# A change to a kernel

A Trainium2 kernel in raw Bass. Each change is traced through the code before it is run; then its result is given, and at the end why.

## The inputs

From the reference program:

~~~python
D_MODEL = 1024
BATCH = 1
SEQ = 256
DEPTH = 1
HEAD_DIM = 64
FOX_HEADS = 8
NSA_HEADS = 8
NSA_GROUPS = 2
NSA_HPG = NSA_HEADS // NSA_GROUPS
BRANCH_WIDTH = 512
N_BRANCH = 2
N_NSA_BRANCH = 3
ROPE_DIM = HEAD_DIM // 4
ROPE_THETA = 500000.0
Q_BLOCK = 128
CMP_LEN = 32
CMP_STRIDE = 16
CMP_HIDDEN = 2 * HEAD_DIM
SLC_LEN = 64
SLC_TOP = 16
WINDOW = 512
FORGET_BIAS_INIT = 4.0
FORCED_SCORE = 1e9
NEG_INF = -1e30
PEER_HEADS = 8
N_KEYS = 128
N_EXPERTS = N_KEYS * N_KEYS
PEER_QDIM = 256
PEER_TOPK = 16
PEER_CHUNK = 128
RMS_EPS = 1e-6
KV_WIDTH = NSA_GROUPS * HEAD_DIM
IN_SPLITS = (BRANCH_WIDTH, BRANCH_WIDTH, BRANCH_WIDTH, FOX_HEADS, BRANCH_WIDTH,
             KV_WIDTH, KV_WIDTH, KV_WIDTH, KV_WIDTH, KV_WIDTH, KV_WIDTH,
             NSA_HEADS * N_NSA_BRANCH, N_BRANCH * D_MODEL)
D_IN = sum(IN_SPLITS)
DELTA_HEAD_DIM = 128
DELTA_WIDTH = D_MODEL // 2
N_DELTA_HEADS = DELTA_WIDTH // DELTA_HEAD_DIM
SHORT_CONV = 5
CHUNK = 64
POOL_WINDOWS = (2, 4, 8, 16)
def setup_inputs(seed=0):
    out = dict(first_inputs(seed))
    for name, value in second_inputs(seed + 1).items():
        if name != "x":
            out[name + "_2"] = value
    return out
def setup_inputs(seed=0):
    import zlib
    import numpy as np
    out = dict(_drawn_inputs(seed))
    spreads = {}
    factors = {'norm_mix': 4.918,
     'fox_f_bias': 16.986,
     'nsa_cmp_pos': 7.747,
     'norm_ffn': 17.191,
     'norm_mix_w_2': 3.113,
     'head_norm_w_2': 5.809,
     'pool_scale_2': 4.03,
     'norm_ffn_w_2': 4.252,
     'norm_final_w_2': 8.081}
    for name, (base, spread) in spreads.items():
        noise = np.random.default_rng([zlib.crc32(name.encode()), seed]).standard_normal(out[name].shape)
        drawn = base * np.exp(spread * noise) if base else spread * noise
        out[name] = __import__('jax').numpy.asarray(drawn.astype(out[name].dtype))
    for name, factor in factors.items():
        out[name] = (out[name] * factor).astype(out[name].dtype)
    return out
~~~

## The kernel

This version passes the check below. Parts that the changes do not touch are left out, as marked.

~~~python
import concourse.bass as bass
from concourse import mybir
from contextlib import ExitStack
F32 = mybir.dt.float32
F32R = mybir.dt.float32r
U32 = mybir.dt.uint32
ALU = mybir.AluOpType
ACT = mybir.ActivationFunctionType
AX = mybir.AxisListType
P = 128
D = 1024
KB = D // P
S = 256
NT = S // P
HW = 1024
PW = 2048
BANK = 512
# ... lines 18 to 20 left out
TOPK = 16
NKEYS = 128
NEXP, CAP = 16, 32
EPS = 1e-6
# ... lines 25 to 28 left out
    def __init__(self, eng, sem, n=0):
        self.eng, self.sem, self.n = eng, sem, n
# ... lines 31 to 58 left out
def build_kernel(nc, A, out):
    ctx = ExitStack()
    with ctx:
        def sb(stack, name, shape, dt=F32):
            return stack.enter_context(nc.sbuf_tensor(name, shape, dt))
        stage_sems = []
        def lasting_sem(name):
            return ctx.enter_context(nc.semaphore(name))
        def sem(name):
            stage_sems.append(nc.alloc_semaphore(name))
            return stage_sems[-1]
# ... lines 70 to 74 left out
        ident = sb(ctx, "ident", [P, P])
# ... lines 76 to 78 left out
        ps = ctx.enter_context(nc.psum_tensor("ps", [P, 8, BANK], F32))
# ... lines 80 to 91 left out
        def link(eng, name, s):
            old = links.get(name)
            links[name] = Link(eng, s, old.n if old else 0)
            return links[name]
        class T:
            pass
        T.nc, T.A, T.ctx, T.sb, T.sem, T.link, T.ps = nc, A, ctx, sb, sem, link, ps
        T.chain_act, T.chain_dve = chain_act, chain_dve
        T.ident, T.h, T.gains, T.ss = ident, h, gains, ss
        T.out, T.arena = out, arena
        T.ring1_tile = ring1_tile
        T.ring1, T.ring2_sems, T.ring3_sems = ring1, ring2_sems, ring3_sems
        def stream1(g):
            return A["stream1"][g]
        T.stream1 = stream1
        def stream2(g):
            return A["stream2"][g]
        T.stream2 = stream2
        x_loaded = sem("x_loaded")
        with nc.Block() as block:
# ... lines 112 to 117 left out
            def _(act):
                act.dma_start(gains[:, :, :], A["gains"]).then_inc(consts_loaded, 16)
                act.dma_start(ident[:, :], A["ident"]).then_inc(consts_loaded, 16)
                act.wait_ge(consts_loaded, 32)
                act.wait_ge(x_loaded, 16)
        T.hT, T.conv_w, T.ab_w = hT, conv_w, ab_w
        T.ring2 = Ring([arena[:, i * PW:(i + 1) * PW] for i in range(RING2)], *ring2_sems)
        second = Carve(arena[:, RING2 * PW:])
        T.utok, T.pool_m, T.qkv = second(2, NT, 256), second(NT, 4, S), second(12, S)
        T.z = arena[:, 14 * PW:14 * PW + DHEADS * S].rearrange("p (h s) -> p h s", h=DHEADS)
        T.split_stack = ExitStack()
# ... lines 129 to 136 left out
    T.parts = r("h_parts", (2, KB, S))
    T.w_parts = r("w_parts", (2, 2, HW))
def front(T, name, gain, ring, g0, groups, small, refill, xs=None, late_gates=None):
    nc, ps, hT, h, ss = T.nc, T.ps, T.hT, T.h, T.ss
    sem = T.sem
    squares_done, mean_done, root_done, scaled = (sem(f"{name}_{s}") for s in ("squares", "mean", "root", "scaled"))
# ... lines 143 to 148 left out
    stack = ExitStack()
    if xs is None:
        xs = T.sb(stack, f"{name}_xs", [P, NT, D])
    def pieces_of(eng, body):
        done = 0
# ... lines 154 to 167 left out
    with nc.Block() as block:
# ... lines 169 to 172 left out
        def _(act):
# ... lines 174 to 176 left out
            nc.scalar.activation(ss[:, 2:4], ss[:, 2:4], ACT.Sqrt).then_inc(root_done, 1)
# ... lines 178 to 185 left out
            for b in range(TB):
                act.wait_ge(bank_ready, b + 1)
                for kk in range(2):
                    k = 2 * b + kk
                    nc.scalar.activation(hT[:, k, :], ps[:, b, kk * S:(kk + 1) * S], ACT.Copy,
                                         scale=T.gains[:, gain, k:k + 1]).then_inc(bank_free, 1)
# ... lines 192 to 214 left out
        def _(dve):
            link = T.link(dve, "dve", T.chain_dve)
            dve.wait_ge(squares_done, NT)
            nc.vector.tensor_scalar(ss[:, 2:4], ss[:, 0:2], 1.0 / D, EPS, ALU.mult, ALU.add).then_inc(mean_done, 1)
# ... lines 219 to 226 left out
            if n_split:
                split_low(0, 0)
                split_low(1, 0)
                for b in range(TB):
                    dve.wait_ge(h_high, b + 1)
                    two = slice(2 * b, 2 * b + 2)
# ... lines 233 to 298 left out
def mixer1(T):
    nc, A, ps, sem = T.nc, T.A, T.ps, T.sem
    stack = ExitStack()
    sb = lambda name, shape: T.sb(stack, name, shape)
    h, hT, ident, ring = T.h, T.hT, T.ident, T.ring1
# ... lines 304 to 326 left out
    def small(pe, done):
# ... lines 328 to 334 left out
        last.then_inc(done, 1)
    gate_high, gate_low, gate_done, gate_kept = [sem(f"merge_{n}") for n in ("high", "low", "done", "kept")]
# ... lines 337 to 377 left out
    def gate_keep(act, pair):
        act.wait_ge(gate_done, 2 * pair + 2)
        at = MERGE + 2 * pair
        nc.scalar.activation(proj[:, at:at + 2, :].rearrange("p b s -> p (b s)"), ps[:, 7, :], ACT.Copy).then_inc(gate_kept, 1)
    def gate_keep_late(dve, pair):
        dve.wait_ge(gate_done, 2 * pair + 2)
        at = MERGE + 2 * pair
        nc.vector.tensor_copy(proj[:, at:at + 2, :].rearrange("p b s -> p (b s)"), ps[:, 7, :]).then_inc(gate_kept, 1)
    with nc.Block() as block:
# ... lines 387 to 454 left out
        def _(act):
# ... lines 456 to 461 left out
            nc.scalar.activation(ft[:, 2, :], ft[:, 2, :], ACT.Ln, bias=1.0).then_inc(fe_ready, 1)
# ... lines 463 to 477 left out
        def _(dve):
            link = T.link(dve, "dve", T.chain_dve)
            nc.vector.memset(kb[:, :, :, NCMP:], 0.0).then_inc(kb_ready, 1)
            for j in range(2):
                tok = proj[:, KC + j, :].rearrange("p (a b) -> p a b", b=16)
                for lh in range(2):
                    nc.vector.tensor_tensor(
# ... lines 485 to 487 left out
                        ALU.add).then_inc(kb_ready, 1)
            nc.vector.tensor_scalar(ft[:, 0, :], ps[:, 4, 0:S], fbias[:, 0:1], None, ALU.add).then_inc(fz_ready, 1)
# ... lines 490 to 520 left out
FOX, CMP, SLC, WIN = range(4)
def attention(T, stack, proj, vtok, gates, clog, kcmp, vcmp, causal, mask_cmp, sel8,
              gate_split_high, gate_split_low, gate_unit, gate_keep, gate_keep_late):
    nc, A, ps, sem = T.nc, T.A, T.ps, T.sem
# ... lines 525 to 544 left out
    with nc.Block() as block:
# ... lines 546 to 554 left out
        def _(pe):
# ... lines 556 to 558 left out
            def score(n):
# ... lines 560 to 564 left out
                for hp in range(2):
                    pair = 2 * hg + hp
# ... lines 567 to 592 left out
            def values(n):
# ... lines 594 to 597 left out
                done = sum(1 for u in units[:n] if u[2] in (FOX, WIN))
                if first and done:
                    pe.wait_ge(out_sb, done)
# ... lines 601 to 614 left out
        def _(dve):
            link = T.link(dve, "dve", T.chain_dve)
            def mask_max(n):
# ... lines 618 to 627 left out
                nc.vector.tensor_tensor(quad(x), sc(n)[:, :, :, 0:w],
                                        m.unsqueeze(1).unsqueeze(1).broadcast_to([P, 2, 2, w]), ALU.add).then_inc(masked, 1)
# ... lines 630 to 632 left out
            def normalise(n):
# ... lines 634 to 645 left out
                nc.vector.tensor_tensor(x, x, stat[:, n % LB, 3, :].unsqueeze(2).broadcast_to([P, 4, w]), ALU.mult).then_inc(p_ready, 1)
# ... lines 647 to 689 left out
    T.yT, T.proj = yT, proj
def merge_and_peer(T):
    nc, A, ps, sem, ring = T.nc, T.A, T.ps, T.sem, T.ring1
    h, hT, ident = T.h, T.hT, T.ident
    arena, yT, proj = T.arena, T.yT, T.proj
    stack = ExitStack()
# ... lines 696 to 706 left out
    DIAGS, WQ = 8, 2 * HEADS
# ... lines 708 to 711 left out
    diag = carve(DIAGS, P)
# ... lines 713 to 715 left out
    ab, abf, i12 = carve(2, TOPK).bitcast(U32), carve(2, TOPK), carve(2, TOPK)
# ... lines 717 to 746 left out
    uses, turn, before = {}, [], []
# ... lines 748 to 759 left out
    dot_done, gelu_done, coef_ready, diag_ready, slot_free, peer_res = (sem(n) for n in (
# ... lines 761 to 774 left out
    f_high, f_low, f_done, f_kept = (sem(f"mix2_{n}") for n in ("high", "low", "done", "kept"))
# ... lines 776 to 781 left out
    with nc.Block() as block:
# ... lines 783 to 832 left out
        def _(pe):
# ... lines 834 to 912 left out
            def picks(j):
                for n in range(G * j, G * j + G):
                    t, first, last_pick = n // (PICKS // NT), n % (PICKS // NT) == 0, (n + 1) % (PICKS // NT) == 0
                    pe.wait_ge(diag_ready, n + 1)
# ... lines 917 to 996 left out
        def _(act):
# ... lines 998 to 1001 left out
            def squares(t, b):
                act.wait_ge(res_done, 2 * t + b + 1)
                cols = slice(b * BANK, (b + 1) * BANK)
                nc.scalar.activation(xs[:, t, cols], h[:, t, cols], ACT.Square,
                                     accum_out=ssq[:, 2 * t + b:2 * t + b + 1]).then_inc(squares_done, 1)
            def root(t):
                act.wait_ge(mean_done, t + 1)
                nc.scalar.activation(ssq[:, 8 + t:9 + t], ssq[:, 6 + t:7 + t], ACT.Sqrt).then_inc(root_done, 1)
            def evacuate(t):
                act.wait_ge(bank_ready, 2 * t + 1)
                for k in range(4):
                    nc.scalar.activation(hT[:, k, tok(t)], ps[:, 2 * t, k * P:(k + 1) * P], ACT.Copy,
                                         scale=T.gains[:, 1, k:k + 1]).then_inc(h_act, 1)
# ... lines 1015 to 1048 left out
            def second_root(t):
                act.wait_ge(fin_mean, t + 1)
                nc.scalar.activation(fss[:, t, 6:8], fss[:, t, 4:6], ACT.Sqrt).then_inc(fin_root, 1)
            def second_evacuate(t):
                act.wait_ge(fin_bank, 2 * t + 1)
                for k in range(4):
                    nc.scalar.activation(hT[:, k, tok(t)], ps[:, 4 * t, k * P:(k + 1) * P], ACT.Copy,
                                         scale=T.gains[:, 2, k:k + 1]).then_inc(fin_act, 1)
# ... lines 1057 to 1066 left out
            def coefficients(i):
# ... lines 1068 to 1072 left out
                for n in range(n0, n0 + size):
                    if n >= DIAGS:
                        act.wait_ge(slot_free, n - DIAGS + 1)
                    nc.scalar.activation(diag[:, n % DIAGS, :], ident[:, :], ACT.Copy,
                                         scale=coef[:, u % 2, n % TOPK:n % TOPK + 1]).then_inc(diag_ready, 1)
# ... lines 1078 to 1163 left out
            nc.scalar.activation(h[:, 1, :], gained[1], ACT.Copy, scale=fss[:, 1, 8:9]).then_inc(fin_row, 1)
# ... lines 1165 to 1172 left out
        def _(dve):
            link = T.link(dve, "dve", T.chain_dve)
            for c in range(4):
# ... lines 1176 to 1182 left out
                nc.vector.tensor_tensor(merged[:, 2 * c:2 * c + 2, :].rearrange("p b s -> p (b s)"),
                                        mt[:, c % 2, 0, :], mt[:, c % 2, 1, :], ALU.add).then_inc(merge_ready, 1)
            def residual(t, b):
# ... lines 1186 to 1190 left out
                nc.vector.tensor_tensor(x, x, ps[:, 4 + 2 * t + b, :], ALU.add).then_inc(res_done, 1)
            def mean(t):
# ... lines 1193 to 1195 left out
                nc.vector.scalar_tensor_tensor(ssq[:, 6 + t:7 + t], ssq[:, 2 * t + 1:2 * t + 2], 1.0 / D, ssq[:, 4 + t:5 + t],
                                               ALU.mult, ALU.add).then_inc(mean_done, 1)
            def scale(t):
# ... lines 1199 to 1237 left out
            def pairs(u):
# ... lines 1239 to 1243 left out
                flat = cand[:, :, :].rearrange("p i j -> p (i j)")
# ... lines 1245 to 1254 left out
            def experts_of(u):
# ... lines 1256 to 1260 left out
                nc.vector.scalar_tensor_tensor(idx[:, u % 3, :], i12[:, 0, :], float(NKEYS), i12[:, 1, :],
                                               ALU.mult, ALU.add).then_inc(idx_ready, 1)
            def dots(i):
                j, n0, size = groups[i]
                for n in range(n0, n0 + size):
                    u, k = n // TOPK, n % TOPK
                    dve.wait_ge(landed[place_of(n)], 16 * turn[n])
                    nc.vector.tensor_tensor_reduce(slot(n)[:, 0:D], slot(n)[:, 0:D], xrow(j // (QUADS // NT)), 1.0, 0.0,
                                                   ALU.mult, ALU.add, act_in[:, u % 2, k:k + 1]).then_inc(dot_done, 1)
# ... lines 1270 to 1278 left out
            def second_scale(t):
                dve.wait_ge(fin_root, t + 1)
                nc.vector.reciprocal(fss[:, t, 8:10], fss[:, t, 6:8]).then_inc(fin_inv, 1)
# ... lines 1282 to 1333 left out
            for j in range(1, QUADS):
                for n, i in enumerate(of_quad(j)):
# ... lines 1336 to 1343 left out
                    if n == 0 and j == QUADS // NT + 1:
                        dve.wait_ge(slot_free, FIRST)
                        nc.vector.tensor_tensor(h[:, 0, :], h[:, 0, :], ps[:, 4:6, :].rearrange("p b d -> p (b d)"), ALU.add).then_inc(fin_h, 1)
# ... lines 1347 to 1350 left out
                    if n == 0 and j == QUADS // NT + 4:
# ... lines 1352 to 1355 left out
                        nc.vector.scalar_tensor_tensor(fss[:, 0, 5:6], fss[:, 0, 4:5], EPS, fss[:, 0, 2:3], ALU.mult, ALU.add).then_inc(fin_mean, 1)
# ... lines 1357 to 1369 left out
            for b in range(2):
# ... lines 1371 to 1375 left out
                nc.vector.tensor_tensor(h[:, 1, cols], h[:, 1, cols], ps[:, 6 + b, :], ALU.add).then_inc(fin_h, 1)
# ... lines 1377 to 1386 left out
            link(nc.vector.scalar_tensor_tensor(fss[:, 1, 4:5], fss[:, 1, 1:2], 1.0 / D, fss[:, 1, 0:1], ALU.mult, ALU.add))
            link(nc.vector.scalar_tensor_tensor(fss[:, 1, 2:3], fss[:, 1, 4:5], EPS, fss[:, 1, 2:3], ALU.mult, ALU.add))
            nc.vector.scalar_tensor_tensor(fss[:, 1, 5:6], fss[:, 1, 3:4], 1.0 / D, fss[:, 1, 2:3], ALU.mult, ALU.add).then_inc(fin_mean, 1)
# ... lines 1390 to 1397 left out
class ExpertRing:
# ... lines 1399 to 1406 left out
    def arrived(self, eng, i, pair=0):
        eng.wait_ge(self.loaded[i % RING3], 16 * (i // RING3 + 1) + pair * (16 * PAIR // RING3))
DHEADS, DK, CH = 4, 128, 64
NU = NT * 2 * DHEADS
# ... lines 1411 to 1414 left out
def second_block(T):
    nc, A, ps, sem = T.nc, T.A, T.ps, T.sem
    h, hT, ident = T.h, T.hT, T.ident
    ring = T.ring2
    high = T.arena[:, RING2 * PW:]
    T.expert_ring = ExpertRing(T.arena, *T.ring3_sems)
    stack = ExitStack()
    sb = lambda name, *shape: T.sb(stack, name, [P, *shape])
    utok, pool_m, qkv, z = T.utok, T.pool_m, T.qkv, T.z
    more = Carve(high[:, 8192:])
    vT = more(DHEADS, S)
    more(NT, D)
    dp = more(4, S)
    more(DHEADS, S)
    oT = more(KB, S)
# ... lines 1430 to 1432 left out
    ones = sb("ones", P)
# ... lines 1434 to 1436 left out
    head_norm = sb("head_norm", 1)
    a_log = sb("a_log", 8)
    dt_bias = sb("dt_bias", 8)
    tok2 = sb("tok2", 2, NT, DHEADS, P)
    loads = [(pool_m, "pool_m"), (masks[:, :, :, :], "masks"), (inc[:, :, :], "inc"), (inc_own[:, :, :], "inc_own"),
             (decay_mask[:, :, :], "decay_mask"), (eye_own[:, :], "eye_own"), (same_chunk[:, :], "same_chunk"), (ones[:, :], "ones"),
             (pool_w[:, :, :], "pool_w"),
             (pool_scale[:, :], "pool_scale"), (head_norm[:, :], "head_norm"), (a_log[:, :], "a_log"),
             (dt_bias[:, :], "dt_bias")]
    c2 = sem("second_consts")
# ... lines 1447 to 1462 stand in the diff
        def _(sync):
            for dst, name in loads:
                sync.dma_start(dst, A[name]).then_inc(c2, 16)
        @block.scalar
        def _(act):
            link = T.link(act, "act", T.chain_act)
            for b in range(12):
                nc.scalar.activation(part(b // 4)[:, b % 4, :], qkv[:, b, :], ACT.Copy, scale=conv_w[:, b, 2:3]).then_inc(centre, 1)
            act.wait_ge(ab_ps, 1)
            ab = ps[:, 4, 0:32].rearrange("p (t d c h) -> p t d c h", t=NT, d=2, c=2)
            nc.scalar.activation(abr[:, 0, :, :, :], ab[:, :, :, 0, :], ACT.Copy).then_inc(a_in, 1)
            nc.scalar.activation(beta, ab[:, :, :, 1, :], ACT.Sigmoid).then_inc(ab_in, 1)
            for i in range(2):
                act.wait_ge(conv_done, i + 1)
                nc.scalar.activation(part(i), part(i), ACT.Silu).then_inc(silu_done, 1)
# ... lines 1478 to 1488 stand in the diff
            act.wait_ge(c2, 16 * len(loads))
            link(nc.scalar.activation(abr[:, 1, :, :, :], abr[:, 0, :, :, :], ACT.Abs))
            link(nc.scalar.activation(abr[:, 1, :, :, :], abr[:, 1, :, :, :], ACT.Exp, scale=-1.0))
            nc.scalar.activation(a_log[:, :], a_log[:, :], ACT.Exp).then_inc(al_exp, 1)
            nc.scalar.activation(abr[:, 1, :, :, :], abr[:, 1, :, :, :], ACT.Ln, bias=1.0).then_inc(g_exp, 1)
            for b in range(2):
                act.wait_ge(kv_ps, b + 1)
                nc.scalar.activation(tok2[:, 0, b, :, :], ps[:, 4 + b, :].rearrange("p (h d) -> p h d", h=DHEADS), ACT.Copy)
# ... lines 1497 to 1499 left out
            act.wait_ge(conv_done, 3)
            nc.scalar.activation(part(2), part(2), ACT.Silu).then_inc(v_silu, 1)
            act.wait_ge(pool2_ps, 1)
            for i in range(4):
                nc.scalar.activation(oT[:, 4 + i, :], ps[:, 2 + i // 2, (i % 2) * S:(i % 2 + 1) * S], ACT.Copy, scale=pool_scale[:, i:i + 1])
        @block.vector
        def _(dve):
            link = T.link(dve, "dve", T.chain_dve)
            def convolve(i, blocks, done):
                for tap in (0, 1, 3, 4):
                    off = tap - 2
                    lo, hi = max(0, -off), min(S, S - off)
                    for b in blocks:
                        y = part(i)[:, b % 4, lo:hi]
                        last = nc.vector.scalar_tensor_tensor(y, qkv[:, b, lo + off:hi + off], conv_w[:, b, tap:tap + 1], y,
                                                              ALU.mult, ALU.add)
                    if tap < 4 or not done:
# ... lines 1517 to 1524 stand in the diff
            dve.wait_ge(a_in, 1)
            dve.wait_ge(c2, 16 * len(loads))
            dtb = dt_bias[:, :].rearrange("p (d h) -> p d h", d=2).unsqueeze(1).broadcast_to([P, NT, 2, DHEADS])
            nc.vector.tensor_tensor(abr[:, 0, :, :, :], abr[:, 0, :, :, :], dtb, ALU.add).then_inc(g_in, 1)
            flat = qkT.rearrange("p c h s -> p (c h) s")
# ... lines 1530 to 1545 stand in the diff
            link(nc.vector.scalar_tensor_tensor(abr[:, 2, :, :, :], abr[:, 0, :, :, :], 0.0, abr[:, 1, :, :, :], ALU.max, ALU.add))
            dve.wait_ge(al_exp, 1)
            alb = a_log[:, :].rearrange("p (d h) -> p d h", d=2).unsqueeze(1).broadcast_to([P, NT, 2, DHEADS])
            nc.vector.scalar_tensor_tensor(g_, abr[:, 2, :, :, :], -1.0, alb, ALU.mult, ALU.mult)
            for b in range(2):
                dve.wait_ge(kv_ps, 3 + b)
                nc.vector.tensor_copy(tok2[:, 1, b, :, :], ps[:, 6 + b, :].rearrange("p (h d) -> p h d", h=DHEADS))
        @block.tensor
        def _(pe):
            for t in range(NT):
                for k in range(KB):
                    last = nc.tensor.matmul(ps[:, 4, t * 16:(t + 1) * 16], hT[:, k, t * P:(t + 1) * P], ab_w[:, k, :],
                                            start=(k == 0), stop=(k == KB - 1))
            last.then_inc(ab_ps, 1)
            def token_input(n, t):
                w = ring.piece(8 + n).rearrange("p (k c) -> p k c", k=KB)
                for k in range(KB):
                    last = nc.tensor.matmul(ps[:, 2 + n, t * S:(t + 1) * S], hT[:, k, t * P:(t + 1) * P], w[:, k, :],
# ... lines 1564 to 1584 stand in the diff
                                            pool_m[:, t, i, :], start=(t == 0), stop=(t == NT - 1))
                last.then_inc(pool_ps, 1)
            pe.wait_ge(ab_in, 1)
            pe.wait_ge(kv_ready, 4)
            for b in range(2):
                for hd in range(DHEADS):
                    last = nc.tensor.transpose(ps[:, 4 + b, hd * P:(hd + 1) * P], qkT[:, 1, hd, b * P:(b + 1) * P], ident[:, :])
                last.then_inc(kv_ps, 1)
            pe.wait_ge(pool_sb, 1)
# ... lines 1594 to 1596 left out
            pe.wait_ge(v_silu, 1)
            for b in range(2):
                for hd in range(DHEADS):
                    last = nc.tensor.transpose(ps[:, 6 + b, hd * P:(hd + 1) * P], vT[:, hd, b * P:(b + 1) * P], ident[:, :])
                last.then_inc(kv_ps, 1)
    delta(T, stack, z, oT, masks, inc, inc_own, decay_mask, eye_own, same_chunk, ones, head_norm, tok2, qkT, beta, g_)
def delta(T, stack, z, oT, masks, inc, inc_own, decay_mask, eye_own, same_chunk, ones, head_norm, tok2, qkT, beta, g_):
    nc, A, ps, sem = T.nc, T.A, T.ps, T.sem
    h, ident, ring = T.h, T.ident, T.ring2
    low_c = Carve(T.low[:, :])
    high_c = Carve(T.arena[:, RING2 * PW:])
    kb_, vb, kdec, qdec = (low_c(NU, P) for _ in range(4))
    by_unit = lambda: high_c(2, NT, DHEADS, CH)
    at, qkm, x_, xT = (by_unit() for _ in range(4))
    eg_at = high_c.at
    eg = high_c(2, 2, NT, DHEADS * CH)
    src = Carve(T.low[:, :])
    g_src, b_src = src(2, NT, DHEADS, CH), src(2, NT, DHEADS, CH)
    scal = T.sb(stack, "scal", [P, 6, NU])
    egl = T.sb(stack, "egl", [P, NT, 2, 2, DHEADS])
    grp = lambda x, b: x[:, 4 * b:4 * b + 4, :]
    own = lambda x, b: x[:, b % 2, b // 2, :, :]
    bank4 = lambda b: ps[:, b, :].rearrange("p (h c) -> p h c", h=DHEADS)
    bank_own = lambda b: ps[:, b, 0:DHEADS * CH].rearrange("p (h c) -> p h c", h=DHEADS)
    halves = [slice(0, CH), slice(CH, P)]
# ... lines 1622 to 1627 left out
    with nc.Block() as block:
        @block.vector
        def _(dve):
            link = T.link(dve, "dve", T.chain_dve)
            full = [P, NT, DHEADS, CH]
            for d in range(2):
                nc.vector.tensor_tensor(g_src[:, d, :, :, :], g_[:, :, d, :].unsqueeze(3).broadcast_to(full),
                                        inc_own[:, d, :].unsqueeze(1).unsqueeze(1).broadcast_to(full), ALU.mult).then_inc(src_ready, 1)
# ... lines 1636 to 1638 left out
            for d in range(2):
                nc.vector.tensor_tensor(b_src[:, d, :, :, :], beta[:, :, d, :].unsqueeze(3).broadcast_to(full),
                                        eye_own[:, :].unsqueeze(1).unsqueeze(1).broadcast_to(full), ALU.mult).then_inc(src_ready, 1)
            cum = scal[:, 0, :].rearrange("p (t d h) -> p t d h", t=NT, d=2)
            for d in range(2):
# ... lines 1644 to 1647 left out
                nc.vector.scalar_tensor_tensor(rows, rows, 0.0, decay_mask[:, d, :].unsqueeze(1).broadcast_to([P, NT * DHEADS, CH]),
                                               ALU.min, ALU.add).then_inc(d2_in, 1)
# ... lines 1650 to 1688 left out
        def _(pe):
# ... lines 1690 to 1697 left out
            for d in range(2):
                for ch, rows in enumerate(halves):
                    nc.tensor.matmul(ps[:, 2 * ch + d, :], ones[rows, :], side(g_src, d)[rows], start=True, stop=True).then_inc(row_ps, 1)
# ... lines 1701 to 1719 left out
    with nc.Block() as block:
# ... lines 1721 to 1780 left out
        def _(dve):
            eye = eye_own[:, :].unsqueeze(1).broadcast_to([P, 4, CH])
            for n in range(STEPS):
# ... lines 1784 to 1794 left out
                    nc.vector.tensor_tensor(own(xT, b), own(xT, b), bank_own(3 + 2 * (n % 2)), ALU.subtract).then_inc(x_done, 1)
                if 8 <= n < 16:
                    g = n % 4
                    dst, src, by = ((kb_, tok2[:, 0], scal[:, 3, :]), (vb, tok2[:, 1], all_units(beta)))[n // 4 - 2]
                    nc.vector.tensor_tensor(grp(dst, g), src[:, g // 2, :, :],
                                            by[:, 4 * g:4 * g + 4].unsqueeze(2).broadcast_to([P, 4, P]), ALU.mult)
    later = Carve(T.arena[:, RING2 * PW + eg_at:])
    wT, u_ = later(NU, P), later(NU, P)
    by_side = lambda x: x.rearrange("p (d q) c -> p d q c", d=2)
# ... lines 1804 to 1814 stand in the diff
        t, lo = c // 2, CH * (c % 2)
        return c, (2 * t + d) * 4, slice(lo, lo + CH), t, c % 2
    with nc.Block() as block:
        @block.tensor
        def _(pe):
            for b in range(4):
                for q in range(4):
                    u = 4 * b + q
                    for ch, rows in enumerate(halves):
                        last = nc.tensor.matmul(ps[:, 3 * (b % 2) + ch, q * CH:(q + 1) * CH], kb_[rows, u, :], own(xT, b)[rows, q, :],
                                                start=True, stop=True)
                last.then_inc(wu_ps, 1)
# ... lines 1827 to 1831 left out
                last.then_inc(wu_ps, 1)
                if b >= 1:
                    pe.wait_ge(w_sb, b)
                    pe.wait_ge(u_sb, b)
            pe.wait_ge(w_sb, 4)
            def outputs(st, d):
                c, u0, cols, t, half = place(st, d)
                n = 2 * st + d
                if n >= 2:
                    pe.wait_ge(o_sb, n - 1)
# ... lines 1842 to 1846 left out
                last.then_inc(o_ps, 1)
            for st in range(4):
                if st:
                    for d in range(2):
                        c, u0, cols, t, half = place(st, d)
                        pe.wait_ge(s_sb, 2 * (st - 1) + d + 1)
# ... lines 1853 to 1855 left out
                        last.then_inc(v_ps, 1)
                    outputs(st - 1, 1)
                for d in range(2 if st < 3 else 0):
                    c, u0, cols, t, half = place(st, d)
                    pe.wait_ge(v_sb, 2 * st + d + 1)
                    for q in range(4):
                        last = nc.tensor.matmul(ps[:, 6 + d, q * P:(q + 1) * P], kdec[cols, u0 + q, :], vnew[st % 2][cols, d, q, :],
                                                start=True, stop=True)
                    last.then_inc(s_ps, 1)
                pe.wait_ge(v_sb, 2 * st + 1)
# ... lines 1866 to 1882 stand in the diff
                for n, d, c, u0, cols, t, half in both:
                    if st:
                        dve.wait_ge(v_ps, n - 1)
                        if st >= 2:
                            dve.wait_ge(o_ps, n - 3)
                        nc.vector.tensor_tensor(vnew[st % 2][cols, d, :, :], u_[cols, u0:u0 + 4, :], bank4(2 + d)[cols],
                                                ALU.subtract).then_inc(v_sb, 1)
                    else:
                        nc.vector.tensor_copy(vnew[0][cols, d, :, :], u_[cols, u0:u0 + 4, :]).then_inc(v_sb, 1)
                for n, d, c, u0, cols, t, half in both:
                    if st == 3:
                        continue
                    dve.wait_ge(s_ps, n + 1)
                    if st == 0:
                        nc.vector.tensor_copy(state[1][:, d, :, :], bank4(6 + d)).then_inc(s_sb, 1)
                    else:
                        dve.wait_ge(s_sb, n - 1)
                        for q in range(4):
                            last = nc.vector.scalar_tensor_tensor(state[st + 1][:, d, q, :], state[st][:, d, q, :],
# ... lines 1902 to 1919 stand in the diff
                act.wait_ge(wu_ps, 2 * b + 1)
                both = ps[:, 3 * (b % 2):3 * (b % 2) + 2, 0:DHEADS * CH].rearrange("p a (h c) -> p h a c", h=DHEADS)
                nc.scalar.activation(grp(wT, b).rearrange("p h (a c) -> p h a c", a=2), both, ACT.Copy).then_inc(w_sb, 1)
            for n, (st, d) in enumerate(steps):
                c, u0, cols, t, half = place(st, d)
# ... lines 1925 to 1934 stand in the diff
        def _(sync):
            for i in range(RING2):
                sync.wait_ge(ring.used, G2_EXP - RING2 + i + 1)
                sync.dma_start(T.expert_ring.piece(i), A["experts_in"][0, i // KB, i % KB]).then_inc(T.expert_ring.loaded[i], 16)
        @block.tensor
        def _(pe):
            for c in range(4):
                ring.arrived(pe, G2_OUT + c)
                w = ring.piece(G2_OUT + c).rearrange("p (k c) -> p k c", k=KB)
                for t in range(NT):
                    for k in range(KB):
                        last = nc.tensor.matmul(ps[:, c, t * S:(t + 1) * S], oT[:, k, t * P:(t + 1) * P], w[:, k, :],
# ... lines 1947 to 1949 left out
        def _(dve):
            for c in range(4):
                dve.wait_ge(ring.used, G2_OUT + c + 1)
                x = h[:, :, 256 * c:256 * (c + 1)]
                nc.vector.tensor_tensor(x, x, ps[:, c, :].rearrange("p (t c) -> p t c", t=NT), ALU.add).then_inc(res2, 1)
    stack.close()
    experts(T)
def experts(T):
    nc, A, ps, sem = T.nc, T.A, T.ps, T.sem
    h, hT, ident, ring = T.h, T.hT, T.ident, T.expert_ring
    expert_stack = ExitStack()
    low2 = T.sb(expert_stack, "low2", [P, 3 * PW])
    low_c, over_xs, over_hT = Carve(low2), Carve(low2), Carve(hT[:, :, :].rearrange("p k s -> p (k s)"))
    xs = low_c(NT, D)
    xg = low_c(KB, NEXP * CAP)
# ... lines 1965 to 1967 left out
    yb, sg, hh = over_xs(D), over_xs(BANK), over_xs(BANK)
    hidT = over_hT(4, P)
    stack = ExitStack()
    sb = lambda name, *shape: T.sb(stack, name, [P, *shape])
    router_w, ones, iota_s, tokid = sb("router_w", KB, NEXP), sb("ones2", P), sb("iota_s", S), sb("tokid", NT)
# ... lines 1973 to 1976 left out
    diag = T.sb(stack, "diag", [NEXP, NEXP, CAP])
# ... lines 1978 to 1980 left out
    loads = [(router_w[:, :, :], "router_w"), (ones[:, :], "ones"), (iota_s[:, :], "iota_s"), (tokid[:, :], "tokid")]
# ... lines 1982 to 1987 left out
    def small(pe, done):
# ... lines 1989 to 1993 left out
        last.then_inc(done, 1)
    front(T, "ec", 3, T.ring2, G2_EXP, [], small, refill, xs=xs)
    ex_sub, ex_exp, ex_p, pt_ps, pt_sb, rep_ready, cols_ps, bc_ps, oh_ready, xg_ps, xg_sb = (sem(f"ec_{n}") for n in (
        "sub", "exp", "p", "pt_ps", "pt_sb", "rep", "cols_ps", "bc_ps", "oh", "xg_ps", "xg_sb"))
    xe_ready, xs_high, xs_low = sem("ec_xe"), sem("ec_xs_high"), sem("ec_xs_low")
    with nc.Block() as block:
        @block.vector
        def _(dve):
# ... lines 2002 to 2004 left out
            nc.vector.tensor_tensor(probs[:, :, :], lgt, st[:, 0, :].unsqueeze(2).broadcast_to([P, NT, NEXP]), ALU.subtract).then_inc(ex_sub, 1)
# ... lines 2006 to 2008 left out
            nc.vector.tensor_tensor(probs[:, :, :], probs[:, :, :], st[:, 2, :].unsqueeze(2).broadcast_to([P, NT, NEXP]), ALU.mult).then_inc(ex_p, 1)
# ... lines 2010 to 2012 left out
            for r in range(CAP // 8):
                eight = slice(8 * r, 8 * r + 8)
# ... lines 2015 to 2022 left out
            nc.vector.tensor_tensor(diag[:, :, :], place_f[:, :].unsqueeze(1).broadcast_to([NEXP, NEXP, CAP]),
                                    ident[0:NEXP, 0:NEXP].unsqueeze(2).broadcast_to([NEXP, NEXP, CAP]), ALU.mult).then_inc(rep_ready, 1)
            dve.wait_ge(cols_ps, 1)
            nc.vector.tensor_copy(cols[:, :, :], ps[:, 6, 0:2 * NEXP].rearrange("p (a e) -> p a e", a=2))
            dve.wait_ge(bc_ps, 1)
# ... lines 2028 to 2032 left out
        def _(act):
# ... lines 2034 to 2036 left out
            for k in range(KB):
                act.wait_ge(xg_ps, k + 1)
                nc.scalar.activation(xg[:, k, :], ps[:, k % 4, :], ACT.Copy, scale=T.gains[:, 3, k:k + 1]).then_inc(xg_sb, 1)
# ... lines 2040 to 2044 left out
        def _(pe):
# ... lines 2046 to 2053 left out
            nc.tensor.matmul(ps[:, 7, :], ones[0:NEXP, :], diag[:, :, :].rearrange("p e s -> p (e s)"), start=True, stop=True).then_inc(bc_ps, 1)
# ... lines 2055 to 2073 left out
    with nc.Block() as block:
        @block.sync
        def _(sync):
            def load(q, pair):
                r = q % PER
                e = pair * 2 + q // PER
                sync.wait_ge(ring.used, pair * PAIR + (q - RING3 + 1))
# ... lines 2081 to 2138 left out
        def _(act):
            with act.Fori(0, NEXP) as e:
# ... lines 2141 to 2144 left out
                for half in range(2):
                    act.wait_ge(ring.used, used(2 * KB + 4 * (half + 1), e))
                    nc.scalar.activation(yb[:, half * BANK:(half + 1) * BANK], ps[:, 6 + half, :], ACT.Copy).then_inc(y_ready, 1)
# ... lines 2148 to 2156 left out
            nc.scalar.activation(ss[:, 2:4], ss[:, 2:4], ACT.Sqrt).then_inc(o_root, 1)
            act.wait_ge(o_gained, 2)
            act.wait_ge(o_recip, 1)
            nc.scalar.activation(h[:, 1, :], gained, ACT.Copy, scale=ss[:, 3:4]).then_inc(o_normed[1], 1)
        @block.vector
        def _(dve):
# ... lines 2163 to 2174 left out
            for half in range(2):
                for t in range(NT):
                    cols_h = slice(half * BANK, (half + 1) * BANK)
                    dve.wait_ge(out_ps, 2 * half + t + 1)
                    nc.vector.tensor_tensor(h[:, t, cols_h], h[:, t, cols_h], ps[:, 2 * t + half, :], ALU.add).then_inc(h_ready, 1)
            dve.wait_ge(o_squares, 4)
            link(nc.vector.tensor_tensor(ss[:, 0:2], ssq[:, 0:2], ssq[:, 2:4], ALU.add))
            nc.vector.tensor_scalar(ss[:, 2:4], ss[:, 0:2], 1.0 / D, EPS, ALU.mult, ALU.add).then_inc(o_mean, 1)
            dve.wait_ge(o_root, 1)
            nc.vector.reciprocal(ss[:, 2:4], ss[:, 2:4]).then_inc(o_recip, 1)
# ... lines 2185 to 2196 left out
def host_arrays(inputs):
# ... lines 2198 to 2268 left out
    for lev in range(LEVELS):
        b = 1 << lev
        pair = i[:, None] // (2 * b) == i[None, :] // (2 * b)
# ... lines 2272 to 2296 left out
        return np.stack([cos, sin], axis=1)
# ... lines 2298 to 2328 left out
~~~

## The check

Each version is built for the chip and then run in the instruction-level simulator with its race detector on. The run must end, and the outputs must be finite and agree with the reference within bounds. A version can fail by a data race, a semaphore race, a deadlock, NaN or inf, wrong values, a read of memory that it has not written, or a refusal by the build. The simulator fills memory that was never written with NaN and refuses most reads of bytes that still belong to an earlier tile.

## Change 1, to the kernel above

~~~diff
--- before.py
+++ after.py
@@ -1447,16 +1447,17 @@
     T.low = T.sb(stack, "low", [P, 4 * PW])
     low_c = Carve(T.low)
     sq = low_c(8, S)
-    rs = low_c(4, BANK)
-    eps_c = sb("eps_c", 2)
+    diag = low_c(16, P)
+    rs = sb("rs", 16)
     qk_high = Carve(high)
     qk_high(6144)
     qkT = qk_high(2, DHEADS, S)
     part = lambda i: (qkT[:, i, :, :], qkT[:, i, :, :], vT[:, :, :])[i] if i < 2 else vT[:, :, :]
     abr = sb("abr", 6, NT, 2, DHEADS)
     beta, g_ = abr[:, 4, :, :, :], abr[:, 5, :, :, :]
-    centre, conv_done, silu_done, sq_ready, ss_ps, root, kv_ready, kv_ps, v_silu, ab_in, eps_set, ab_ps, utok_sb = (sem(f"conv_{n}") for n in (
-        "centre", "done", "silu", "sq", "ss_ps", "root", "ready", "kv_ps", "v_silu", "ab", "eps", "ab_ps", "utok_sb"))
+    centre, conv_done, silu_done, sq_ready, ss_ps, ss_sb, root, diag_ready, bc_ps, kv_ready, kv_ps, v_silu, ab_in, ab_ps, utok_sb = (sem(f"conv_{n}") for n in (
+        "centre", "done", "silu", "sq", "ss_ps", "ss_sb", "root", "diag", "bc_ps", "ready", "kv_ps", "v_silu", "ab",
+        "ab_ps", "utok_sb"))
     pool_ps, pool_sb, pool2_ps, g_in, g_exp, al_exp, a_in = (sem(f"pl_{n}") for n in ("ps", "sb", "ps2", "g_in", "g_exp", "al_exp", "a_in"))
     with nc.Block() as block:
         @block.sync
@@ -1478,11 +1479,9 @@
                 if i == 0:
                     act.wait_ge(ring.used, 9)
                     nc.scalar.activation(utok[:, 0, :, :].rearrange("p t c -> p (t c)"), ps[:, 2, :], ACT.Copy).then_inc(utok_sb, 1)
-            act.wait_ge(eps_set, 2)
-            for j in range(4):
-                act.wait_ge(ss_ps, j + 1)
-                nc.scalar.activation(rs[:, j, :], ps[:, (0, 1, 5, 6)[j], :], ACT.Sqrt, bias=eps_c[:, 1 - j // 2:2 - j // 2],
-                                     scale=(float(DK), 1.0)[j // 2]).then_inc(root, 1)
+            for i in range(2):
+                act.wait_ge(ss_sb, i + 1)
+                nc.scalar.activation(rs[:, 8 * i:8 * i + 8], rs[:, 8 * i:8 * i + 8], ACT.Sqrt, scale=(float(DK), 1.0)[i]).then_inc(root, 1)
             act.wait_ge(ring.used, 10)
             nc.scalar.activation(utok[:, 1, :, :].rearrange("p t c -> p (t c)"), ps[:, 3, :], ACT.Copy).then_inc(utok_sb, 1)
             act.wait_ge(g_in, 1)
@@ -1517,8 +1516,6 @@
                         link(last)
                     else:
                         last.then_inc(conv_done, 1)
-            nc.vector.memset(eps_c[:, 0:1], EPS).then_inc(eps_set, 1)
-            nc.vector.memset(eps_c[:, 1:2], EPS * DK).then_inc(eps_set, 1)
             for i in range(2):
                 dve.wait_ge(centre, 4 * (i + 1))
                 convolve(i, range(4 * i, 4 * i + 4), True)
@@ -1530,16 +1527,22 @@
             for i in range(2):
                 dve.wait_ge(silu_done, i + 1)
                 half = flat[:, 4 * i:4 * i + 4, :]
-                for a in range(2):
-                    pair = slice(4 * i + 2 * a, 4 * i + 2 * a + 2)
-                    nc.vector.tensor_tensor(sq[:, pair, :], flat[:, pair, :], flat[:, pair, :], ALU.mult).then_inc(sq_ready, 1)
+                nc.vector.tensor_tensor(sq[:, 4 * i:4 * i + 4, :], half, half, ALU.mult).then_inc(sq_ready, 1)
             dve.wait_ge(centre, 12)
             convolve(2, (8, 9), False)
-            for j in range(4):
-                dve.wait_ge(root, j + 1)
-                link(nc.vector.reciprocal(rs[:, j, :], rs[:, j, :]))
-                two = flat[:, 2 * j:2 * j + 2, :]
-                nc.vector.tensor_tensor(two, two, rs[:, j, :].rearrange("p (a s) -> p a s", a=2), ALU.mult).then_inc(kv_ready, 1)
+            eight = lambda i: slice(8 * i, 8 * i + 8)
+            for i in range(2):
+                dve.wait_ge(ss_ps, i + 1)
+                nc.vector.tensor_scalar(rs[:, eight(i)], ps[:, (7, 0)[i], eight(i)], EPS, None, ALU.add).then_inc(ss_sb, 1)
+            for i in range(2):
+                dve.wait_ge(root, i + 1)
+                link(nc.vector.reciprocal(rs[:, eight(i)], rs[:, eight(i)]))
+                nc.vector.tensor_tensor(diag[:, eight(i), :], ident[:, :].unsqueeze(1).broadcast_to([P, 8, P]),
+                                        rs[:, eight(i)].unsqueeze(2).broadcast_to([P, 8, P]), ALU.mult).then_inc(diag_ready, 1)
+            for b in range(4):
+                dve.wait_ge(bc_ps, b + 1)
+                two = flat[:, 2 * b:2 * b + 2, :]
+                nc.vector.tensor_tensor(two, two, ps[:, (0, 1, 5, 6)[b], :].rearrange("p (a s) -> p a s", a=2), ALU.mult).then_inc(kv_ready, 1)
             convolve(2, (10, 11), True)
             dve.wait_ge(g_in, 1)
             dve.wait_ge(g_exp, 1)
@@ -1564,21 +1567,30 @@
                                             start=(k == 0), stop=(k == KB - 1))
                 if t == NT - 1:
                     last.then_inc(ring.used, 1)
-            def squares(j):
-                pe.wait_ge(sq_ready, j + 1)
-                nc.tensor.matmul(ps[:, (0, 1, 5, 6)[j], :], ones[:, :], sq[:, 2 * j:2 * j + 2, :].rearrange("p a s -> p (a s)"),
-                                 start=True, stop=True).then_inc(ss_ps, 1)
+            def squares(i):
+                pe.wait_ge(sq_ready, i + 1)
+                for a in range(4 * i, 4 * i + 4):
+                    for t in range(NT):
+                        last = nc.tensor.matmul(ps[:, (7, 0)[i], a * NT + t:a * NT + t + 1], sq[:, a, t * P:(t + 1) * P], ones[:, 0:1],
+                                                start=True, stop=True)
+                last.then_inc(ss_ps, 1)
+            def spread(b):
+                pe.wait_ge(diag_ready, b // 2 + 1)
+                nc.tensor.matmul(ps[:, (0, 1, 5, 6)[b], :], ones[:, :], diag[:, 4 * b:4 * b + 4, :].rearrange("p a c -> p (a c)"),
+                                 start=True, stop=True).then_inc(bc_ps, 1)
             ring.arrived(pe, 8)
             token_input(0, 0)
             token_input(0, 1)
             ring.arrived(pe, 9)
             token_input(1, 0)
             pe.wait_ge(c2, 16 * len(loads))
-            for j in range(4):
-                squares(j)
+            squares(0)
+            squares(1)
             token_input(1, 1)
+            for b in range(4):
+                spread(b)
             pe.wait_ge(utok_sb, 2)
-            pe.wait_ge(root, 4)
+            pe.wait_ge(kv_ready, 2)
             for i in range(4):
                 for t in range(NT):
                     last = nc.tensor.matmul(ps[:, i // 2, (i % 2) * S:(i % 2 + 1) * S], utok[:, i // 2, t, (i % 2) * P:(i % 2 + 1) * P],
@@ -1804,11 +1816,11 @@
     vnew = [tok2[:, 0, :, :, :], by_side(kb_[:, 8:16, :])]
     state = [None, tok2[:, 1, :, :, :], by_side(vb[:, 0:8, :]), by_side(vb[:, 8:16, :])]
     od = Carve(T.arena[:, RING2 * PW + 8192:])(2, DHEADS, S)
-    wu_ps, w_sb, u_sb, v_ps, v_sb, s_ps, s_sb, o_ps, o_sb, on_sq, on_ps, on_rt, o_ready = (sem(f"scan_{n}") for n in (
-        "wu_ps", "w_sb", "u_sb", "v_ps", "v_sb", "s_ps", "s_sb", "o_ps", "o_sb", "on_sq", "on_ps", "on_rt", "o_ready"))
-    eps_set = sem("scan_eps")
-    eps_o = T.sb(stack, "eps_o", [P, 1])
-    orn = kb_[:, 0:8, :].rearrange("p (b a) c -> p b (a c)", b=2)
+    wu_ps, w_sb, u_sb, v_ps, v_sb, s_ps, s_sb, o_ps, o_sb, o_sum, on_sq, on_ps, on_ms, on_rt, on_r, o_ready = (sem(f"scan_{n}") for n in (
+        "wu_ps", "w_sb", "u_sb", "v_ps", "v_sb", "s_ps", "s_sb", "o_ps", "o_sb", "o_sum", "on_sq", "on_ps", "on_ms", "on_rt", "on_r", "o_ready"))
+    on_diag, on_bc = sem("scan_on_diag"), sem("scan_on_bc")
+    orn = T.sb(stack, "orn", [P, 8])
+    odiag = kb_[:, 0:8, :]
     steps = [(st, d) for st in range(4) for d in range(2)]
     def place(st, d):
         c = st if d == 0 else 3 - st
@@ -1866,17 +1878,22 @@
                 outputs(st, 0)
             pe.wait_ge(v_sb, 8)
             outputs(3, 1)
+            pe.wait_ge(on_sq, 1)
+            for hd in range(DHEADS):
+                for t in range(NT):
+                    last = nc.tensor.matmul(ps[:, 0, hd * NT + t:hd * NT + t + 1], od[:, 1, hd, t * P:(t + 1) * P], ones[:, 0:1],
+                                            start=True, stop=True)
+            last.then_inc(on_ps, 1)
             for b in range(2):
-                pe.wait_ge(on_sq, b + 1)
-                nc.tensor.matmul(ps[:, b, :], ones[:, :], od[:, 1, 2 * b:2 * b + 2, :].rearrange("p a s -> p (a s)"),
-                                 start=True, stop=True).then_inc(on_ps, 1)
+                pe.wait_ge(on_diag, b + 1)
+                nc.tensor.matmul(ps[:, 2 + b, :], ones[:, :], odiag[:, 4 * b:4 * b + 4, :].rearrange("p a c -> p (a c)"),
+                                 start=True, stop=True).then_inc(on_bc, 1)
         @block.vector
         def _(dve):
             link = T.link(dve, "dve", T.chain_dve)
             for b in range(4):
                 dve.wait_ge(wu_ps, 2 * b + 2)
                 nc.vector.tensor_copy(grp(u_, b), bank4(3 * (b % 2) + 2)).then_inc(u_sb, 1)
-            nc.vector.memset(eps_o[:, :], EPS).then_inc(eps_set, 1)
             dve.wait_ge(u_sb, 4)
             for st in range(4):
                 both = [(2 * st + d, d, *place(st, d)) for d in range(2)]
@@ -1902,18 +1919,21 @@
                                                                   egl[:, t, d, half, q:q + 1], bank4(6 + d)[:, q, :], ALU.mult, ALU.add)
                         last.then_inc(s_sb, 1)
             dve.wait_ge(o_sb, 8)
-            two = lambda x, b: x[:, 2 * b:2 * b + 2, :]
             o, sqd = od[:, 0, :, :], od[:, 1, :, :]
+            link(nc.vector.tensor_tensor(o, o, sqd, ALU.add))
+            nc.vector.tensor_tensor(sqd, o, o, ALU.mult).then_inc(on_sq, 1)
+            dve.wait_ge(on_ps, 1)
+            nc.vector.tensor_scalar(orn[:, :], ps[:, 0, 0:8], 1.0 / DK, EPS, ALU.mult, ALU.add).then_inc(on_ms, 1)
+            link(nc.vector.scalar_tensor_tensor(o, o, head_norm[:, 0:1], z[:, :, :], ALU.mult, ALU.mult))
+            dve.wait_ge(on_rt, 1)
+            link(nc.vector.reciprocal(orn[:, :], orn[:, :]))
             for b in range(2):
-                link(nc.vector.tensor_tensor(two(o, b), two(o, b), two(sqd, b), ALU.add))
-                nc.vector.tensor_tensor(two(sqd, b), two(o, b), two(o, b), ALU.mult).then_inc(on_sq, 1)
+                nc.vector.tensor_tensor(odiag[:, 4 * b:4 * b + 4, :], ident[:, :].unsqueeze(1).broadcast_to([P, 4, P]),
+                                        orn[:, 4 * b:4 * b + 4].unsqueeze(2).broadcast_to([P, 4, P]), ALU.mult).then_inc(on_diag, 1)
             for b in range(2):
-                dve.wait_ge(on_sq, b + 1)
-                link(nc.vector.scalar_tensor_tensor(two(o, b), two(o, b), head_norm[:, 0:1], two(z, b), ALU.mult, ALU.mult))
-            for b in range(2):
-                dve.wait_ge(on_rt, b + 1)
-                link(nc.vector.reciprocal(orn[:, b, :], orn[:, b, :]))
-                nc.vector.tensor_tensor(two(oT, b), two(o, b), orn[:, b, :].rearrange("p (a s) -> p a s", a=2), ALU.mult).then_inc(o_ready, 1)
+                dve.wait_ge(on_bc, b + 1)
+                nc.vector.tensor_tensor(oT[:, 2 * b:2 * b + 2, :], o[:, 2 * b:2 * b + 2, :], ps[:, 2 + b, :].rearrange("p (a s) -> p a s", a=2),
+                                        ALU.mult).then_inc(o_ready, 1)
         @block.scalar
         def _(act):
             for b in range(4):
@@ -1925,10 +1945,8 @@
                 act.wait_ge(o_ps, n + 1)
                 nc.scalar.activation(od[:, d, :, c * CH:(c + 1) * CH], ps[:, 4 + d, 0:S].rearrange("p (h s) -> p h s", h=4),
                                      ACT.Copy).then_inc(o_sb, 1)
-            act.wait_ge(eps_set, 1)
-            for b in range(2):
-                act.wait_ge(on_ps, b + 1)
-                nc.scalar.activation(orn[:, b, :], ps[:, b, :], ACT.Sqrt, bias=eps_o[:, 0:1], scale=1.0 / DK).then_inc(on_rt, 1)
+            act.wait_ge(on_ms, 1)
+            nc.scalar.activation(orn[:, :], orn[:, :], ACT.Sqrt).then_inc(on_rt, 1)
     res2 = sem("res2")
     with nc.Block() as block:
         @block.sync
~~~

### Trace

1. The diff, hunk by hunk.
- Setup of `second_block`: `rs` becomes a 16-column tensor, `diag = low_c(16, P)` takes its old place in `low`, `eps_c` and `eps_set` go, and `ss_sb`, `diag_ready`, `bc_ps` come.
- ACT: four 512-column Sqrts become two 8-column ones on `rs`.
- DVE: two memsets are removed. There are two squares, two EPS adds from banks 7 and 0, reciprocals, two `diag` builds, and four multiplies reading banks 0, 1, 5, 6.
- PE: `squares(i)` writes single columns in bank 7 or 0. `spread(b)` writes banks 0, 1, 5, 6. The pool gate changes from `root` 4 to `kv_ready` 2.
- Setup of the scan: `orn` is `[P, 8]`, `odiag = kb_[:, 0:8, :]`, with new semaphores.
- Scan PE, DVE and ACT: column sums in bank 0, spread into banks 2 and 3, one Sqrt.

2. Names and sizes. The first tuple has 15 targets, from `centre` to `utok_sb`, and 15 strings in the same order. The scan tuple has 16 and 16, and `on_diag, on_bc` are two and two. `o_sum` and `on_r` are never used, which is harmless. `low` has 4*2048 = 8192 columns. `sq` takes 0..2047 and `diag` takes 16*128 = 2048, so 2048..4095, exactly the old `rs` range. New SBUF tensors add 64 + 32 bytes against 8 + 4 removed. A total cannot be formed and the growth is tiny. The stage's semaphore total is not printed either; the net growth is six.

3. Do the column sums have the right shape? `sq[:, a, t*P:(t+1)*P]` is stationary, with K = 128 features and M = 128 tokens, and `ones[:, 0:1]` is moving. The Trainium skill's TensorE page gives `lhsT.T @ rhs`, hence token sums in one column. For i=0, a=0..3 and t=0..1 give columns 0..7 of bank 7. For i=1, a=4..7 gives columns 8..15 of bank 0. DVE reads `ps[:, (7, 0)[i], eight(i)]`, which is 0:8 of bank 7 and 8:16 of bank 0. These match. Each matmul has start=True beside finished columns. The PSUM page says that the start flag clears bits, not data, and no column is accumulated a second time, so all eight survive.

4. Is the arithmetic the same? Before, q used sqrt(DK*ss + EPS*DK) and k used sqrt(ss + EPS). Now `EPS` is added first and ACT scales by `(float(DK), 1.0)[i]`, giving DK*(ss+EPS) for i=0 and ss+EPS for i=1. They agree. The removed memsets had `eps_set` as their only waiter, and that wait is removed too.

5. Does the spread return each value to its token? `diag[p, j, c]` is ident[p,c]*rs[p,j]. Multiplying by all-ones gives rs[c,j] on every partition. For b=0, j=0..3 means (a=0,t=0),(0,1),(1,0),(1,1), so column a*256+t*128+c, matching `flat[:, 0:2, :]`. For b=3, j=12..15 is a=6,7, matching `flat[:, 6:8, :]`. `diag_ready` b//2+1 is 1,1,2,2; slots 0..7 come with the first increment and 8..15 with the second. All operands are fp32, and the off-diagonal products are zeros of finite values.

6. Does `spread(0)` overwrite bank 0 while DVE still reads squares from it? The wait is `diag_ready` 1. Both EPS adds stand on the DVE queue ahead of that first `diag` build. `link(nc.vector.reciprocal(...))` also comes between. The skill's PSUM page makes DVE a strict FIFO, and the VectorE page's warning about the flush concerns a read after a write. Here the question is an earlier read against an increment two instructions later, with a linked completion between. The bank 0 read is finished, so no collision arises.

7. `rs` ordering. DVE writes `rs[:, 0:8]` with `ss_sb` 1. ACT waits for that, rewrites in place and raises `root` 1. DVE waits, takes the reciprocal and links before the `diag` read. The second half is the same at value 2. While ACT works on 0:8, DVE may write 8:16, which are disjoint bytes. RAW on DVE is covered by `link`, whose visible class carries the chain semaphore.

8. Could the first block deadlock? PE runs squares(0), squares(1), token_input(1,1), then spread. `sq_ready` 1 and 2 come from DVE after `silu_done`, before it waits on `ss_ps`. ACT then waits on `ss_sb` 1, 2, which DVE posts without needing ACT beyond `centre` 12 and the silus. ACT raises `root` twice before `ring.used` 10, which PE posts after token_input(1,1) without waiting on `root`. DVE builds `diag`; PE spreads; DVE posts `kv_ready`. PE then waits for `utok_sb` 2, which ACT posts after the roots, and `kv_ready` 2. Every wait is met.

9. Do the pool matmuls overwrite a live bank? They write `ps[:, i // 2, ...]`, banks 0 and 1. The last reads there are the DVE multiplies b=0 and 1, closed by `pe.wait_ge(kv_ready, 2)`. DVE may still read banks 5 and 6, which are different. The key transposes into banks 4 and 5 follow `kv_ready` 4. The value transposes into 6 and 7 follow `v_silu`, which depends on `conv_done` 3, posted by DVE after all four multiplies and after the bank 7 read. Token inputs keep banks 2 and 3. The lines of the pool copy are left out, but its source banks have not changed.

10. First use of constants. PE waits `c2` for all loads before squares, so `ones` is written. `ident` is completed in the first block by `consts_loaded`. `delta` receives `ones` as a parameter and binds `ident` itself.

11. Scan PSUM. PE writes column sums into bank 0 after `on_sq` 1. Bank 0 last served `wT` for b=2, read by ACT, and PE has waited `w_sb` 4. `spread` goes into banks 2 and 3; these held v products for d=0,1, last read by DVE before `v_sb` 8, and PE waits `v_sb` 8 before `outputs(3, 1)`. Bank 3 was also a w bank for b=3, closed by `w_sb` 4. ACT's remaining reads are banks 4 and 5, which are not touched.

12. Scan data. After `o_sb` 8, DVE adds into `o` with a link, then squares into `sqd` and posts `on_sq`. PE reads `sqd`. Columns hd*NT+t are 0..7 and DVE reads `ps[:, 0, 0:8]` after `on_ps` 1. The value ss/DK+EPS equals the old scale plus bias. ACT waits `on_ms` 1 and DVE waits `on_rt` 1. Between them DVE rewrites only `o`; PE's operand is `sqd`, so there is no overlap. The reciprocal is linked before `odiag` is built.

13. Is `odiag` free? `kb_[:, 0:8, :]` fed the wu matmuls, and DVE waited `wu_ps` up to 8. `vnew[1]` is `kb_[:, 8:16, :]`, disjoint. States 2 and 3 lie in `vb`. `on_diag` b+1 covers slots 4b..4b+3, heads 2b and 2b+1. The final multiply reads `ps[:, 2 + b, :]` after `on_bc` b+1, while PE may write bank 3 as DVE reads bank 2; these are different banks. `oT` begins 5120 columns past `od`'s start and `od` is 2048 wide, so they are disjoint.

14. Operand legality. Every new DVE op has at most one PSUM input, SBUF pairs start at partition 0, PSUM is written only by PE in fp32, and each 512-column output fits one bank. Broadcasts with zero step already occur in this form.

15. Weighing. No fault was found. The riskiest new access is `spread(0)` writing bank 0 after DVE's read of the squares there; `pe.wait_ge(diag_ready, b // 2 + 1)`, with both adds queued ahead of the linked reciprocal, closes it. What remains is what the left-out lines could hold, such as a name clash or a semaphore total. The forecast is a pass.

Verdict before the run: it passes the check (chance of passing: 90 in 100).

### Result

The version passed the check.

## Why change 1 passed

A near version failed with a data race:

~~~text
PsumBankConflict: PSUM bank conflict (core 0): DVE READ(ps) and the earlier PE WRITE(ps) both use PSUM bank 7, partitions 0-31, and nothing orders them: the earlier instruction is PE instruction #2929 and engine DVE is only synchronized with PE instructions through #2921.
Prior Instruction I-8122 :  PE Matmult out=[dt.float32@ps_set+3599:[[4096, 128], [1, 1]]] in=[dt.float32@ones_set:[[128, 128], [1, 1]], dt.float32@low_set+1920:[[8192, 128], [1, 128]]] start_tensor_calc=True stop_tensor_calc=True tile_size=(128, 128) tile_position=(0, 0)  update:S[conv_ss_ps]++1
[cut]
~~~

From that version to this one:

~~~diff
--- before.py
+++ after.py
@@ -1534,5 +1534,5 @@
             for i in range(2):
                 dve.wait_ge(ss_ps, i + 1)
-                nc.vector.tensor_scalar(rs[:, eight(i)], ps[:, 7, eight(i)], EPS, None, ALU.add).then_inc(ss_sb, 1)
+                nc.vector.tensor_scalar(rs[:, eight(i)], ps[:, (7, 0)[i], eight(i)], EPS, None, ALU.add).then_inc(ss_sb, 1)
             for i in range(2):
                 dve.wait_ge(root, i + 1)
@@ -1572,5 +1572,5 @@
                 for a in range(4 * i, 4 * i + 4):
                     for t in range(NT):
-                        last = nc.tensor.matmul(ps[:, 7, a * NT + t:a * NT + t + 1], sq[:, a, t * P:(t + 1) * P], ones[:, 0:1],
+                        last = nc.tensor.matmul(ps[:, (7, 0)[i], a * NT + t:a * NT + t + 1], sq[:, a, t * P:(t + 1) * P], ones[:, 0:1],
                                                 start=True, stop=True)
                 last.then_inc(ss_ps, 1)
~~~

The easiest place to break is the handover of the column sums. PE runs `squares(0)` and then `squares(1)` with no wait on DVE's read. `ss_ps` reaches 1 after the first eight matmuls, and DVE may then read columns 0 to 7 while PE writes the next eight.

The rule comes from the message and agrees with the Trainium skill's PSUM page: two engines must be ordered per bank and 32-partition quadrant, even on disjoint columns. `ps[:, (7, 0)[i], ...]`, on both the matmul and the `tensor_scalar`, keeps it. DVE reads bank 7 while PE writes bank 0, and reads bank 0 only after `ss_ps` 2.

The near version used `ps[:, 7, ...]` for both halves. Offset 3599 is 7*512 + 15, column 15, and `low_set+1920` is 7*256 + 128, so the named matmul is a=7, t=1, the last of `squares(1)`. DVE was synchronized through #2921, and #2929 is eight matmuls later, the size of `squares(1)`. The DVE instruction is cut from the message; it is likely the `tensor_scalar` with i=0, after `dve.wait_ge(ss_ps, 1)`.

Bank 0 is reused by `spread(0)`, but only after `diag_ready` 1, which DVE posts behind both adds and the linked reciprocal.

The trace in hindsight. The forecast was right, but the reasons were partial. Step 3 recorded the two banks and only matched addresses and columns. It never asked whether DVE's first read overlaps `squares(1)`, the access that the near version got wrong. Step 15 named `spread(0)` as the riskiest access; that one was soundly closed in step 6.

Step 8 is false in "without needing ACT beyond `centre` 12 and the silus": DVE also runs `dve.wait_ge(a_in, 1)` before the squares. ACT posts `a_in` before its silus, so no deadlock follows.

The pass settles step 15's doubts about a name clash and the semaphore total, which rested on left-out lines. Behaviour on a chip was not run.

To carry over. When a PE result is split into halves signalled separately, check which PSUM bank PE writes for the second half while another engine reads the first. Disjoint columns of one bank in the same quadrant are not enough without an ordering wait.
